# Tensor engine order in the expert pipeline: where the activation transpose of one item sits relative to the up projection of the next

A Trainium2 kernel in raw Bass, reviewed for correctness before it was run.

## The reference

~~~python
import math
import jax, jax.numpy as jnp
from jax import lax
import numpy as np
D_MODEL = 1024
BATCH = 1
SEQ = 512
DEPTH = 1
GRID_W = 64
CTX_LEN = 256
RET_HEADS = 4
RET_DK = D_MODEL // RET_HEADS
RET_DV = 2 * D_MODEL // RET_HEADS
RET_CHUNK = 128
DIFF_DH = 64
DIFF_HEADS = D_MODEL // (2 * DIFF_DH)
DIFF_DV = 2 * DIFF_DH
Q_BLOCK = 128
N_EXPERTS = 32
TOP_K = 4
D_FF = D_MODEL
SWIGLU_LIMIT = 7.0
SWIGLU_ALPHA = 1.702
MOE_BLOCK = 128
ROPE_BASE = 10000.0
EPS = 1e-6
RET_QK_W = RET_HEADS * RET_DK
RET_V_W = RET_HEADS * RET_DV
DIFF_QK_W = DIFF_HEADS * 2 * DIFF_DH
DIFF_V_W = DIFF_HEADS * DIFF_DV
IN_SPLITS = (RET_QK_W, RET_QK_W, RET_V_W, RET_V_W, DIFF_QK_W, DIFF_QK_W, DIFF_V_W, D_MODEL, D_MODEL)
IN_COLS = sum(IN_SPLITS)
kernel_name = "hybrid_retention_diffattn_moe_dit_block"
def _rmsnorm(x, g):
    xf = x.astype(jnp.float32)
    y = xf * lax.rsqrt(jnp.mean(xf * xf, axis=-1, keepdims=True) + EPS)
    return (y * g.astype(jnp.float32)).astype(x.dtype)
def _modulate(h, shift, scale):
    return h * (1.0 + scale) + shift
def _rope_axis(x, pos):
    half = x.shape[-1] // 2
    inv = ROPE_BASE ** (-jnp.arange(half, dtype=jnp.float32) / half)
    ang = pos.astype(jnp.float32)[:, None] * inv[None, :]
    cos, sin = jnp.cos(ang), jnp.sin(ang)
    x1 = x[..., :half].astype(jnp.float32)
    x2 = x[..., half:].astype(jnp.float32)
    return jnp.concatenate([x1 * cos - x2 * sin, x1 * sin + x2 * cos], axis=-1).astype(x.dtype)
def _rope_2d(x, row, col):
    d2 = x.shape[-1] // 2
    return jnp.concatenate([_rope_axis(x[..., :d2], row), _rope_axis(x[..., d2:], col)], axis=-1)
def _project(h, w_in):
    p = h @ w_in
    return jnp.split(p, np.cumsum(IN_SPLITS)[:-1].tolist(), axis=-1)
def _ret_heads(t, d):
    b, l, _ = t.shape
    return t.reshape(b, l, RET_HEADS, d).transpose(0, 2, 1, 3).astype(jnp.float32)
def _retention_scan(q, k, v, log_gamma, s0):
    b, h, l, _ = q.shape
    dv = v.shape[-1]
    n = l // RET_CHUNK
    def chunks(t):
        return t.reshape(b, h, n, RET_CHUNK, t.shape[-1]).transpose(2, 0, 1, 3, 4)
    j = jnp.arange(RET_CHUNK, dtype=jnp.float32)
    diff = j[:, None] - j[None, :]
    lg = log_gamma.astype(jnp.float32)
    decay_in = jnp.where(diff >= 0, jnp.exp(lg[:, None, None] * jnp.maximum(diff, 0.0)), 0.0)
    q_decay = jnp.exp(lg[:, None] * (j + 1.0))[:, :, None]
    k_decay = jnp.exp(lg[:, None] * (RET_CHUNK - 1.0 - j))[:, :, None]
    chunk_decay = jnp.exp(lg * RET_CHUNK)[:, None, None]
    def step(s, qkv):
        qc, kc, vc = qkv
        inner = jnp.einsum('bhid,bhjd->bhij', qc, kc) * decay_in
        o = jnp.einsum('bhij,bhjv->bhiv', inner, vc) + jnp.einsum('bhid,bhdv->bhiv', qc * q_decay, s)
        s = chunk_decay * s + jnp.einsum('bhjd,bhjv->bhdv', kc * k_decay, vc)
        return s, o
    s_fin, o = lax.scan(step, s0, (chunks(q), chunks(k), chunks(v)))
    return o.transpose(1, 2, 0, 3, 4).reshape(b, h, l, dv), s_fin
def _retention_bidir(q, k, v, log_g_fwd, log_g_bwd, s0_fwd, s0_bwd):
    o_f, s_f = _retention_scan(q, k, v, log_g_fwd, s0_fwd)
    flip = lambda t: t[:, :, ::-1]
    o_b, s_b = _retention_scan(flip(q), flip(k), flip(v), log_g_bwd, s0_bwd)
    return o_f + flip(o_b), s_f, s_b
def _diff_qk(t, g, row, col):
    b, l, _ = t.shape
    t = _rmsnorm(t.reshape(b, l, DIFF_HEADS, 2, DIFF_DH), g).transpose(0, 2, 3, 1, 4)
    if row is not None:
        t = _rope_2d(t, row, col)
    return t[:, :, 0], t[:, :, 1]
def _diff_attend(q1, q2, k1, k2, v, lam):
    scale = DIFF_DH ** -0.5
    s1 = jnp.einsum('bhqd,bhkd->bhqk', q1, k1).astype(jnp.float32) * scale
    s2 = jnp.einsum('bhqd,bhkd->bhqk', q2, k2).astype(jnp.float32) * scale
    a = jax.nn.softmax(s1, axis=-1) - lam * jax.nn.softmax(s2, axis=-1)
    return jnp.einsum('bhqk,bhkv->bhqv', a.astype(v.dtype), v)
def _diff_attend_blocks(q1, q2, k1, k2, v, lam):
    b, h, l, dh = q1.shape
    nb = l // Q_BLOCK
    blk = lambda t: t.reshape(b, h, nb, Q_BLOCK, dh).transpose(2, 0, 1, 3, 4)
    o = lax.map(lambda qq: _diff_attend(qq[0], qq[1], k1, k2, v, lam), (blk(q1), blk(q2)))
    return o.transpose(1, 2, 0, 3, 4).reshape(b, h, l, v.shape[-1])
def _moe(h, router_w, router_b, w1, b1, w2, b2):
    b, l, d = h.shape
    xt = h.reshape(-1, d)
    t = xt.shape[0]
    logits = (xt @ router_w + router_b).astype(jnp.float32)
    top_val, top_idx = lax.top_k(logits, TOP_K)
    gate = jax.nn.softmax(top_val, axis=-1)
    p = t * TOP_K
    expert_flat = top_idx.reshape(-1)
    order = jnp.argsort(expert_flat)
    sorted_e = expert_flat[order]
    counts = jnp.bincount(expert_flat, length=N_EXPERTS)
    padded = (counts + MOE_BLOCK - 1) // MOE_BLOCK * MOE_BLOCK
    pad_end = jnp.cumsum(padded)
    pad_start = pad_end - padded
    cnt_start = jnp.cumsum(counts) - counts
    dest = pad_start[sorted_e] + jnp.arange(p, dtype=jnp.int32) - cnt_start[sorted_e]
    n_blocks = -(-p // MOE_BLOCK) + N_EXPERTS
    rows = n_blocks * MOE_BLOCK
    row_tok = jnp.full((rows,), t, dtype=jnp.int32).at[dest].set((order // TOP_K).astype(jnp.int32))
    row_gate = jnp.zeros((rows,), jnp.float32).at[dest].set(gate.reshape(-1)[order])
    block_e = jnp.minimum(jnp.searchsorted(pad_end, jnp.arange(n_blocks) * MOE_BLOCK, side='right'),
                          N_EXPERTS - 1)
    x_pad = jnp.concatenate([xt, jnp.zeros((1, d), xt.dtype)], axis=0)
    xb = x_pad[row_tok].reshape(n_blocks, MOE_BLOCK, d)
    def expert_block(args):
        xblk, e = args
        hh = xblk @ w1[e] + b1[e]
        glu = jnp.minimum(hh[:, :D_FF], SWIGLU_LIMIT)
        lin = jnp.clip(hh[:, D_FF:], -SWIGLU_LIMIT, SWIGLU_LIMIT)
        act = glu * jax.nn.sigmoid(SWIGLU_ALPHA * glu) * (lin + 1.0)
        return act @ w2[e] + b2[e]
    yb = lax.map(expert_block, (xb, block_e)).reshape(rows, d)
    y = jax.ops.segment_sum(yb * row_gate[:, None].astype(yb.dtype), row_tok, num_segments=t + 1)[:t]
    return y.reshape(b, l, d)
def _layer(x, ctx, c, c_ctx, row, col, layer_idx, need_ctx_out,
           norm1_g, norm2_g, w_mod, b_mod, w_in, ret_decay_logit, ret_norm_g,
           diff_q_norm_g, diff_k_norm_g, diff_lambda, diff_norm_g,
           w_br_ret, w_br_diff, w_out, router_w, router_b, exp_w1, exp_b1, exp_w2, exp_b2):
    b, l, d = x.shape
    mod_l = (jax.nn.silu(c) @ w_mod + b_mod)[:, None, :]
    mod_c = (jax.nn.silu(c_ctx) @ w_mod + b_mod)[None, None, :]
    sh_a, sc_a, g_a, sh_f, sc_f, g_f = jnp.split(mod_l, 6, axis=-1)
    csh_a, csc_a, cg_a, csh_f, csc_f, cg_f = jnp.split(mod_c, 6, axis=-1)
    hl = _modulate(_rmsnorm(x, norm1_g), sh_a, sc_a)
    hc = _modulate(_rmsnorm(ctx, norm1_g), csh_a, csc_a)
    rq, rk, rv, rg, dq, dk, dv, ga, gb = _project(hl, w_in)
    crq, crk, crv, crg, cdq, cdk, cdv, cga, cgb = _project(hc, w_in)
    log_g = jax.nn.log_sigmoid(ret_decay_logit.astype(jnp.float32))
    qs = RET_DK ** -0.5
    lq = _rope_2d(_ret_heads(rq, RET_DK) * qs, row, col)
    lk = _rope_2d(_ret_heads(rk, RET_DK), row, col)
    lv = _ret_heads(rv, RET_DV)
    cq = _ret_heads(crq, RET_DK) * qs
    ck = _ret_heads(crk, RET_DK)
    cv = _ret_heads(crv, RET_DV)
    s0 = jnp.zeros((b, RET_HEADS, RET_DK, RET_DV), jnp.float32)
    ret_c, s_f, s_b = _retention_bidir(cq, ck, cv, log_g[0], log_g[1], s0, s0)
    ret_l, _, _ = _retention_bidir(lq, lk, lv, log_g[0], log_g[1], s_f, s_b)
    def ret_branch(o, gate):
        y = _rmsnorm(o, ret_norm_g[:, None, :])
        y = y.transpose(0, 2, 1, 3).reshape(o.shape[0], o.shape[2], RET_V_W).astype(gate.dtype)
        return (y * jax.nn.silu(gate)) @ w_br_ret
    lambda_init = 0.8 - 0.6 * math.exp(-0.3 * layer_idx)
    lp = diff_lambda.astype(jnp.float32)
    lam = jnp.exp(jnp.sum(lp[0] * lp[1])) - jnp.exp(jnp.sum(lp[2] * lp[3])) + lambda_init
    lq1, lq2 = _diff_qk(dq, diff_q_norm_g, row, col)
    lk1, lk2 = _diff_qk(dk, diff_k_norm_g, row, col)
    cq1, cq2 = _diff_qk(cdq, diff_q_norm_g, None, None)
    ck1, ck2 = _diff_qk(cdk, diff_k_norm_g, None, None)
    lvd = dv.reshape(b, l, DIFF_HEADS, DIFF_DV).transpose(0, 2, 1, 3)
    cvd = cdv.reshape(b, ctx.shape[1], DIFF_HEADS, DIFF_DV).transpose(0, 2, 1, 3)
    k1_all = jnp.concatenate([ck1, lk1], axis=2)
    k2_all = jnp.concatenate([ck2, lk2], axis=2)
    v_all = jnp.concatenate([cvd, lvd], axis=2)
    diff_l = _diff_attend_blocks(lq1, lq2, k1_all, k2_all, v_all, lam)
    def diff_branch(o):
        y = _rmsnorm(o, diff_norm_g) * (1.0 - lambda_init)
        y = y.transpose(0, 2, 1, 3).reshape(o.shape[0], o.shape[2], DIFF_V_W)
        return y @ w_br_diff
    def merge(yr, yd, gate_r, gate_d):
        return (jax.nn.sigmoid(gate_r) * yr + jax.nn.sigmoid(gate_d) * yd) @ w_out
    x_new = x + g_a * merge(ret_branch(ret_l, rg), diff_branch(diff_l), ga, gb)
    x_new = x_new + g_f * _moe(_modulate(_rmsnorm(x_new, norm2_g), sh_f, sc_f),
                               router_w, router_b, exp_w1, exp_b1, exp_w2, exp_b2)
    if need_ctx_out:
        diff_c = _diff_attend(cq1, cq2, ck1, ck2, cvd, lam)
        ctx = ctx + cg_a * merge(ret_branch(ret_c, crg), diff_branch(diff_c), cga, cgb)
        ctx = ctx + cg_f * _moe(_modulate(_rmsnorm(ctx, norm2_g), csh_f, csc_f),
                                router_w, router_b, exp_w1, exp_b1, exp_w2, exp_b2)
    return x_new, ctx
def setup_inputs(seed: int = 0) -> dict:
    key = jax.random.key(seed)
    ks = jax.random.split(key, 32)
    f32 = jnp.float32
    nrm = lambda k, shape, s: jax.random.normal(k, shape, f32) * s
    decay_base = jnp.asarray(np.log(2.0 ** (5 + np.arange(RET_HEADS)) - 1.0), f32)
    return {
        "x": nrm(ks[0], (BATCH, SEQ, D_MODEL), 1.0),
        "c": nrm(ks[1], (BATCH, D_MODEL), 1.0),
        "ctx": nrm(ks[2], (BATCH, CTX_LEN, D_MODEL), 1.0),
        "c_ctx": nrm(ks[3], (D_MODEL,), 1.0),
        "norm1_g": 1.0 + nrm(ks[4], (DEPTH, D_MODEL), 0.1),
        "norm2_g": 1.0 + nrm(ks[5], (DEPTH, D_MODEL), 0.1),
        "w_mod": nrm(ks[6], (DEPTH, D_MODEL, 6 * D_MODEL), 0.5 * D_MODEL ** -0.5),
        "b_mod": nrm(ks[7], (DEPTH, 6 * D_MODEL), 0.02),
        "w_in": nrm(ks[8], (DEPTH, D_MODEL, IN_COLS), D_MODEL ** -0.5),
        "ret_decay_logit": decay_base[None, None, :] + nrm(ks[9], (DEPTH, 2, RET_HEADS), 0.1),
        "ret_norm_g": 1.0 + nrm(ks[10], (DEPTH, RET_HEADS, RET_DV), 0.1),
        "diff_q_norm_g": 1.0 + nrm(ks[11], (DEPTH, DIFF_DH), 0.1),
        "diff_k_norm_g": 1.0 + nrm(ks[12], (DEPTH, DIFF_DH), 0.1),
        "diff_lambda": nrm(ks[13], (DEPTH, 4, DIFF_DH), 0.1),
        "diff_norm_g": 1.0 + nrm(ks[14], (DEPTH, DIFF_DV), 0.1),
        "w_br_ret": nrm(ks[15], (DEPTH, RET_V_W, D_MODEL), RET_V_W ** -0.5),
        "w_br_diff": nrm(ks[16], (DEPTH, DIFF_V_W, D_MODEL), DIFF_V_W ** -0.5),
        "w_out": nrm(ks[17], (DEPTH, D_MODEL, D_MODEL), D_MODEL ** -0.5),
        "router_w": nrm(ks[18], (DEPTH, D_MODEL, N_EXPERTS), D_MODEL ** -0.5),
        "router_b": nrm(ks[19], (DEPTH, N_EXPERTS), 0.01),
        "exp_w1": nrm(ks[20], (DEPTH, N_EXPERTS, D_MODEL, 2 * D_FF), D_MODEL ** -0.5),
        "exp_b1": nrm(ks[21], (DEPTH, N_EXPERTS, 2 * D_FF), 0.02),
        "exp_w2": nrm(ks[22], (DEPTH, N_EXPERTS, D_FF, D_MODEL), D_FF ** -0.5),
        "exp_b2": nrm(ks[23], (DEPTH, N_EXPERTS, D_MODEL), 0.02),
    }
def reference(x, c, ctx, c_ctx, norm1_g, norm2_g, w_mod, b_mod, w_in, ret_decay_logit, ret_norm_g,
              diff_q_norm_g, diff_k_norm_g, diff_lambda, diff_norm_g, w_br_ret, w_br_diff, w_out,
              router_w, router_b, exp_w1, exp_b1, exp_w2, exp_b2):
    n_tok = x.shape[1]
    ROWS = n_tok // GRID_W
    row = jnp.repeat(jnp.arange(ROWS, dtype=jnp.int32), GRID_W)
    col = jnp.tile(jnp.arange(GRID_W, dtype=jnp.int32), ROWS)
    for i in range(DEPTH):
        x, ctx = _layer(x, ctx, c, c_ctx, row, col, i, i < DEPTH - 1,
                        norm1_g[i], norm2_g[i], w_mod[i], b_mod[i], w_in[i], ret_decay_logit[i], ret_norm_g[i],
                        diff_q_norm_g[i], diff_k_norm_g[i], diff_lambda[i], diff_norm_g[i],
                        w_br_ret[i], w_br_diff[i], w_out[i], router_w[i], router_b[i],
                        exp_w1[i], exp_b1[i], exp_w2[i], exp_b2[i])
    return x
_drawn_inputs = setup_inputs
def setup_inputs(seed=0):
    import zlib
    import numpy as np
    out = dict(_drawn_inputs(seed))
    spreads = {}
    factors = {'ret_norm_g': 3.147,
     'diff_q_norm_g': 5.822,
     'diff_k_norm_g': 6.012,
     'diff_lambda': 8.0,
     'diff_norm_g': 2.776,
     'router_b': 4.099,
     'exp_b1': 8.0,
     'exp_b2': 8.0}
    for name, (base, spread) in spreads.items():
        noise = np.random.default_rng([zlib.crc32(name.encode()), seed]).standard_normal(out[name].shape)
        drawn = base * np.exp(spread * noise) if base else spread * noise
        out[name] = __import__('jax').numpy.asarray(drawn.astype(out[name].dtype))
    for name, factor in factors.items():
        out[name] = (out[name] * factor).astype(out[name].dtype)
    return out
~~~

## The kernel before

This version passed the check below.

Parts that the change does not touch are left out, as marked.

~~~python
import math
from contextlib import ExitStack
import concourse.bass as bass
from concourse import mybir
F32 = mybir.dt.float32
F32R = mybir.dt.float32r
BF16 = mybir.dt.bfloat16
I32 = mybir.dt.int32
U32 = mybir.dt.uint32
ALU = mybir.AluOpType
ACT = mybir.ActivationFunctionType
AX = mybir.AxisListType
P = 128
D = 1024
KC = D // P
L = 512
LT = L // P
C = 256
CT = C // P
T = L + C
TT = T // P
COL = 512
KH = 4
NRAW = 2
RSLOTS = 4
NSPL = 2
ERAW = 6
ESPL = 6
AHEAD = 2
TURNED_AT, GIVE_AT = 5, 7
RET_HEADS = 4
DK = D // RET_HEADS
DV = 2 * D // RET_HEADS
GRID_W = 64
GRID_H = L // GRID_W
DH = 64
HG = 4
GROUPS = 2
N_EXPERTS = 32
TOP_K = 4
LIMIT = 7.0
ALPHA = 1.702
GLU_TOP = ALPHA * LIMIT / (1.0 + math.exp(-ALPHA * LIMIT))
EPS = 1e-6
LAMBDA_INIT = 0.2
H = P // 2
SLOTS_H = L // H
FULL, REST = divmod(L * TOP_K, (SLOTS_H - 1) * H + 1)
OVER = FULL * (SLOTS_H - 2) + max(0, (REST - 1) // H - 1)
MAX_BLOCKS = N_EXPERTS + OVER
ITEMS = MAX_BLOCKS + 2
WIDE = N_EXPERTS // 2
LAST = N_EXPERTS - 1
NEWS = OVER + 2
FIRST_LATE = N_EXPERTS - 2
# ... lines 56 to 59 left out
RQ, RK, RV, RG, DQ, DKK, DVV, GA, GB = 0, 1024, 2048, 4096, 6144, 7168, 8192, 9216, 10240
MOD_N = 8
MOD_SLOTS = 4
PLAIN = 4
MOD_COLS = (0, 2, 1, 3)
RET0 = 0
RET = (RET0, 0, 0)
HEAD_N = 8
PIECES = 4
PIECE_STEPS = KC + 2
DIFF0 = RET0 + HEAD_N * RET_HEADS
DIFF = (DIFF0, 0, 0)
Q_AT, GA_AT, K_AT, GB_AT = (-2, 10), 2, (6, 14), 18
V_AT, FILL_AT, BR_AT, NEXT_AT = ((K_AT[0] + d, K_AT[1] + d) for d in (2, 4, 6, 8))
# ... lines 74 to 77 left out
FIRST = 8
FIRST_DOWN, LAST_DOWN = (0, 1, 2), (3,)
C_ID = 0
C_TRI = C_ID + P
C_WIN = C_TRI + P
WIN = 2 * L - P
C_ROPE_R = C_WIN + WIN
C_ROPE_D = C_ROPE_R + 2 * GRID_H + 2 * GRID_W
C_IOTA = C_ROPE_D + LT * 2 * DH
C_TOK = C_IOTA + N_EXPERTS
C_THR = C_TOK + LT
C_CODE = C_THR + 1
C_EXP = C_CODE + 1
C_EYE3 = C_EXP + 1
N_CONST = C_EYE3 + N_EXPERTS
A_WORDS = 17920
A_XT, A_X, A_SQ, A_MOD, A_BMOD = 0, 6144, 12288, 13824, 15872
A_RAWQK = 0
A_QT, A_KT, A_V, A_GATE, A_DEC, A_TMP = 3072, 4096, 5632, 8704, 10752, 12288
A_ACC = A_WORDS - 4096
A_PROB = 0
A_AT = 3072
A_OY, A_DV, A_DQT, A_DKT = 4608, 5632, 8704, 10752
A_ACC2 = 0
A_XN = 4096
A_GFB, A_GAB, A_A2B, A_SH2B = 8192, 9216, 10240, 11264
A_H2T = 0
A_HT = 12288
A_BSRC = 2048
A_GAP = 13312
A_RT = 15872
A_EW = 10240
A_PICK, A_SLOTS = 14336, 15360
A_XG, A_Y, A_GS, A_TH, A_AC = 0, 1024, 14848, 3072, 9216
A_SPLIT = (A_XN, A_BSRC), (A_XN + 2048, A_RT)
MOD_A = 2 * D // COL
V_BANKS = (5, 6, 7, 0, 1, 2)
G_BANKS = (3, 4, 5, 6)
QK_BANKS = (1, 2, 3, 4)
# ... lines 117 to 120 left out
Q_BANKS = ((1, 2, 3, 4), (5, 6, 0, 7))
K_BANKS = ((5, 6, 7, 0, 1, 2), (5, 6, 7, 0, 1, 2))
TURN_BANKS = ((3, 4), (3, 4))
GA_BANKS = (5, 6, 7, 0, 1, 2, 3, 4)
GB_BANKS = (5, 6, 0, 7, 4, 5, 6, 7)
V_SEQ = ((3, 4, 5, 0, 1, 2), (3, 4, 5, 0, 1, 2))
DONE_HEAD = 10
DONE_HEADS = DONE_HEAD * RET_HEADS
PT_SLOTS = 4
QK_OUTS, ROPES = 8, 7
DONE_Q, DONE_K, DONE_V = ((DONE_HEADS + a, DONE_HEADS + b) for a, b in ((0, 13), (3, 16), (8, 21)))
DONE_OUT = DONE_HEADS + 26
OUT_PART = ((0, 1), (0, 0), (1, 0), (1, 1))
OUT_RAW = (2, 0, 1, 3)
# ... lines 135 to 138 left out
TURN_CUTS = ((0, COL), (COL, T))
def at(i, per, k):
    return i * per + k
def chunk(i, j):
    return j if isinstance(i, int) and i == 0 else i * MOE_N - (MOE_N - FIRST) + j
def rounds(i, j):
    first = (j if isinstance(i, int) and i == 0 else j - (MOE_N - FIRST)) % ERAW
    before = (first < MOD_SLOTS) + (first + MOD_SLOTS < MOD_N) + (first in OUT_RAW[::3])
    if isinstance(i, int) and i == 0:
        return before + j // ERAW
    return i * (MOE_N // ERAW) + before + (j - (MOE_N - FIRST)) // ERAW
def act_bank(i, hf):
    return 6 + hf if isinstance(i, int) and i == 0 else hf
def raw_slot(i, j):
    return j % ERAW if isinstance(i, int) and i == 0 else (j - (MOE_N - FIRST)) % ERAW
class Steps:
    def __init__(self, eng, sem, base=0):
# ... lines 156 to 173 left out
def build(nc, a, scratch):
    mod_d, h2_d, list_d, acc_d, accr_d = scratch
    ctx = ExitStack()
    with ctx:
        def sb(name, shape, dt=F32):
            return ctx.enter_context(nc.sbuf_tensor(name, shape, dt))
        def sem(name):
            return ctx.enter_context(nc.semaphore(name))
# ... lines 182 to 230 left out
        ps = ctx.enter_context(nc.psum_tensor("ps", [P, 8, 512], F32))
# ... lines 232 to 359 left out
        sel2_used = sem("sel2_used")
        glu_done = sem("glu_done")
        act_done = sem("act_done")
        moe_step = sem("moe_step")
        act_turned = sem("act_turned")
        act_hi = sem("act_hi")
# ... lines 366 to 460 left out
        def _(sp):
            def load(src, base, per, i, j, cols=COL):
                m = base - RET0 + j - NRAW + 1
                if isinstance(i, int) and per * i + base - RET0 + j < NRAW:
                    if per * i + base - RET0 + j:
                        sp.wait_ge(mod_lo, MOD_SLOTS + 1 - PLAIN)
# ... lines 467 to 577 left out
            def one(e):
                return slice(e, e + 1) if isinstance(e, int) else bass.ds(e, 1)
            def load_w1(e, i, j):
                if isinstance(i, int) and i == 0 and j < RSLOTS:
                    sp.wait_ge(hi_made, OUT0 - RET0 + OUT_RAW.index(j) + 1)
                    sp.wait_ge(lo_made, OUT0 - RET0 + OUT_RAW.index(j) + 1)
                elif not (isinstance(i, int) and i == 0) or j >= ERAW:
                    sp.wait_ge(e_lo, chunk(i, j) - ERAW + 1)
                sp.dma_start(e_raw[raw_slot(i, j)], a["exp_w1"][one(e), j * P:(j + 1) * P, :].rearrange(
# ... lines 587 to 635 left out
        def _(pool):
# ... lines 637 to 687 left out
            PD = LT + TT + LT
# ... lines 689 to 766 left out
            def rows_of(i, place, half, buf):
                m = H if half else P
                if not isinstance(i, int) or i > 1:
                    pool.wait_ge(y_added, i * 16 - 16)
                    hold()
                if buf is None:
                    if not isinstance(i, int) or i > FIRST_LATE:
                        pool.tensor_copy(cur[0:H, :], soon[0:H, :]).then_inc(cur_ready, 1)
                        pool.wait_ge(cur_ready, i)
# ... lines 776 to 789 left out
            def item(i, half_b, half, half2, buf_b, buf):
                place = place_of(i, half)
                place2 = place_of(i + 2, half2)
                if not isinstance(i, int) or i > 1:
                    scatter(i - 2, half_b, buf_b)
                next_gather(i, place2, i * 2 if buf is None else i + 1, half2)
# ... lines 796 to 832 left out
        def _(act):
            def hi(base, per, i, j):
                s = j % NRAW
                if not (isinstance(i, int) and per * i + base + j - RET0 < NSPL):
                    act.wait_ge(w_used, at(i, per, base - RET0 + j - NSPL + 1))
                act.wait_ge(raw_loaded[s], at(i, 16 * per // NRAW, 16 * (base // NRAW + j // NRAW + 1)))
# ... lines 839 to 905 left out
            NQ, NU = LT + TT, LT * HG
# ... lines 907 to 1129 left out
            def hi_e(i, j):
                if isinstance(i, int) and i == 0 and j < ESPL:
                    act.wait_ge(tile_done, DONE_OUT + 2 * LT)
                    if j == KH:
# ... lines 1134 to 1150 left out
            def one_hot(to, i):
                e = i if isinstance(i, int) and i < 2 else act.value_load(
                    items_i[0:1, bass.ds(i + ITEMS, 1)], min_val=0, max_val=N_EXPERTS - 1)
                col = slice(C_EYE3 + e, C_EYE3 + e + 1) if isinstance(e, int) else bass.ds(e + C_EYE3, 1)
                return act.activation(to, cst[:, col].broadcast_to((P, P)), ACT.Copy)
            def write_sel(i):
                if not (isinstance(i, int) and i == 0):
                    act.wait_ge(sel_used, i)
                one_hot(sel, i).then_inc(sel_ready, 1)
            def write_sel2(i):
                if not (isinstance(i, int) and i == 0):
                    act.wait_ge(sel2_used, i)
                one_hot(sel2, i).then_inc(sel2_ready, 1)
            def glu(i):
                act.wait_ge(e_used, chunk(i, FIRST - 1) + 1)
                act.activation(F(A_GS, D), psf[:, 2 * COL:4 * COL], ACT.Silu, scale=ALPHA).then_inc(glu_done, 1)
            def glu_half(n):
                act.wait_ge(up_full, n * 2 + 1)
                act.activation(F(A_GS, D)[0:H], psf[0:H, 2 * COL:4 * COL], ACT.Silu, scale=ALPHA).then_inc(glu_done, 1)
            def act_high(i, half, halves=(0, 1)):
                m = H if half else P
# ... lines 1172 to 1181 left out
            def lower_y(i):
                act.wait_ge(e_used, chunk(i + 1, MOE_N - 1) + 1)
                act.activation(low_banks[:, 0:2, :], ps[H:P, 6:8, :], ACT.Copy).then_inc(y_low, 1)
            def item(i, half_b, half_a, half, half_n, n=None):
                for j in range(AHEAD, TURNED_AT):
                    hi_e(i, j)
                if half_b:
                    lower_y(i - 2)
                act_high(i - 1, half_a)
                if not (isinstance(i, int) and i == 1):
                    write_sel2(i - 1)
                for j in range(TURNED_AT, MOE_N):
# ... lines 1194 to 1276 left out
        def _(dve):
            V = nc.vector
# ... lines 1279 to 1567 left out
            NQ, NU = LT + TT, LT * HG
# ... lines 1569 to 1845 left out
            def lo_e(i, j):
                s = raw_slot(i, j)
                dve.wait_ge(e_hi, chunk(i, j) + 1)
                dve.wait_ge(e_loaded[s], rounds(i, j) * 16 + 16)
                if isinstance(i, int) and i == 0 and j == KH + 1:
                    dve.wait_ge(listed, 16 * LT * TOP_K)
                V.tensor_tensor(e_wlo[s], e_raw[s], e_whi[s].bitcast(F32),
# ... lines 1853 to 1859 left out
            E = N_EXPERTS
# ... lines 1861 to 1969 left out
            def activate(i, between):
                dve.wait_ge(e_used, chunk(i, FIRST - 1) + 1)
                V.tensor_scalar(ac, psf[:, 4 * COL:6 * COL], 1.0 - LIMIT, 1.0 + LIMIT, ALU.max,
                                ALU.min).then_inc(moe_step, 1)
                between()
                dve.wait_ge(glu_done, i + 1)
                dve.wait_ge(moe_step, i + 1)
                V.scalar_tensor_tensor(out=ac, in0=gs, scalar=GLU_TOP, in1=ac, op0=ALU.min,
                                       op1=ALU.mult).then_inc(act_done, 1)
            def activate_half(i, n, between):
                dve.wait_ge(up_full, n * 2 + 2)
                V.tensor_scalar(ac[0:H], psf[0:H, 4 * COL:6 * COL], 1.0 - LIMIT, 1.0 + LIMIT, ALU.max,
                                ALU.min).then_inc(moe_step, 1)
                between()
                dve.wait_ge(glu_done, i + 1)
                dve.wait_ge(moe_step, i + 1)
                V.scalar_tensor_tensor(out=ac[0:H], in0=gs[0:H], scalar=GLU_TOP, in1=ac[0:H], op0=ALU.min,
                                       op1=ALU.mult).then_inc(act_done, 1)
# ... lines 1988 to 1996 left out
            def give_y(i, last, buf):
                dve.wait_ge(cur_ready, i + 1)
                if not isinstance(i, int) or i:
                    dve.wait_ge(y_added, i * 16)
                dve.wait_ge(e_used, last + 1)
# ... lines 2002 to 2004 left out
            def give_half(i, n, buf):
                dve.wait_ge(cur_ready, i + 1)
                if buf is not None:
                    dve.wait_ge(y_added, i * 16)
                dve.wait_ge(y_full, n)
                scale = (cur if buf is None else cur_of[buf])[0:H, 1:2].bitcast(F32)
                V.scalar_tensor_tensor(out=F(A_Y, D)[0:H], in0=psf[0:H, 6 * COL:8 * COL], scalar=scale,
                                       in1=F(A_GFB, D)[0:H], op0=ALU.mult, op1=ALU.mult).then_inc(y_out, 1)
            def item(i, half_b, half_a, half, half_n, buf_b, n=None, n_b=None):
                for j in range(AHEAD, TURNED_AT):
                    lo_e(i, j)
                act_low(i - 1, half_a)
                for j in range(TURNED_AT, GIVE_AT):
                    lo_e(i, j)
                if half_b:
                    give_half(i - 2, n_b, buf_b)
                elif not isinstance(i, int) or i > 1:
                    give_y(i - 2, chunk(i - 1, MOE_N - 1), buf_b)
                for j in range(GIVE_AT, MOE_N):
# ... lines 2024 to 2079 left out
        def _(pe):
# ... lines 2081 to 2314 left out
            NQ, NU = LT + TT, LT * HG
# ... lines 2316 to 2463 left out
                for c in range(4):
                    k = 4 * q + c
                    last = pe.transpose(ps[:, n, c * P:(c + 1) * P], F(A_XN, LT, D)[:, t, k * P:(k + 1) * P], ident)
                last.then_inc(h2_turned, 1)
            def shift_product():
                pe.wait_ge(s_const, 16 * 11)
                pe.wait_ge(rw_loaded, 32)
                for k in range(KC):
                    last = mm(ps[:, 6, 0:N_EXPERTS], mcols[:, 1, k:k + 1].broadcast_to((P, P)), rw[:, k, :],
                              k == 0, k == KC - 1)
                last.then_inc(lg_done, 1)
            def logits(t, q):
                pe.wait_ge(h2_out, 2 * t + q + 1)
                for k in range(4 * q, 4 * q + 4):
                    last = mm(ps[:, 2 * t, 0:N_EXPERTS], F(A_H2T, 2, KC, P)[:, t % 2, k, :], rw[:, k, :],
                              k == 0, k == KC - 1)
                if q:
                    last.then_inc(lg_done, 1)
            def places(t):
                pe.wait_ge(m_ready, t + 1)
                o = ps[:, 2 * t, 64:64 + N_EXPERTS]
                if t:
                    mm(o, allone, earlier[:, t, :], True, False)
                mm(o, tri, mask3[:, t, 0:32], t == 0, True).then_inc(pos_done, 1)
            def keep_busy(n, bank=5):
                for _ in range(n):
                    mm(ps[:, bank, 0:2 * P], ident, cst[:, C_ID:C_ID + 2 * P], True, True)
            def first_rows(t):
                pe.wait_ge(pick_ready, t + 1)
                for e in range(2):
                    last = mm(ps[:, 1, 4 * e:4 * e + 4], pick[:, t, e, :], dense[:, t, 0:4], t == 0 and e == 0,
                              t == LT - 1 and e == 1, True)
                if t == LT - 1:
                    last.then_inc(route_step, 1)
            for t in range(2):
                for c in (1, 0):
                    out_part(t, c, 0)
            for t in range(2):
                for c in range(2):
                    out_part(t, c, 1)
            pe.wait_ge(gg_tanh, 2 * KC)
            pe.wait_ge(ones_made, 1)
            out_part(2, 0, 0)
            shift_product()
            turn_rows(0, 0)
            turn_rows(0, 1)
            out_part(2, 0, 1)
            pe.wait_ge(mod_vec, 3)
            logits(0, 0)
            logits(0, 1)
            out_part(2, 1, 0)
            turn_rows(1, 0)
            turn_rows(1, 1)
            out_part(2, 1, 1)
            logits(1, 0)
            logits(1, 1)
            out_part(3, 0, 0)
            places(0)
            turn_rows(2, 0)
            out_part(3, 0, 1)
            places(1)
            turn_rows(2, 1)
            out_part(3, 1, 0)
            logits(2, 0)
            logits(2, 1)
            turn_rows(3, 0)
            first_rows(0)
            out_part(3, 1, 1)
            first_rows(1)
            logits(3, 0)
            places(2)
            turn_rows(3, 1)
            keep_busy(2)
            logits(3, 1)
            keep_busy(3)
            first_rows(2)
            places(3)
            keep_busy(2)
            first_rows(3)
            E = N_EXPERTS
            pe.wait_ge(m_ready, LT)
            for t in range(LT):
                mm(ps[:, 3, E:2 * E], allone, mask3[:, t, :], t == 0, t == LT - 1)
            for t in range(LT):
                last = mm(ps[0:E, 3, 0:1], mask3[:, t, :], ones[:, 0:1], t == 0, t == LT - 1)
            last.then_inc(route_step, 1)
            keep_busy(1)
            pe.wait_ge(flag_ready, 1)
            expert, n_more, parts = cst[0:E, C_EXP:C_EXP + 1], small[0:E, 6:7], small[0:E, 10:11]
            at_rank, valid, part_no = (rank_rows[0:E, k, 0:m] for k, m in ((3, E), (4, NEWS), (5, NEWS)))
            mm(ps[0:1, 3, 3 * E:4 * E], expert, at_rank, True, True)
            mm(ps[0:E, 3, 2 * E:2 * E + 1], tri[0:E, 0:E], n_more, True, True).then_inc(route_step, 1)
            keep_busy(1)
            pe.wait_ge(flag_ready, 2)
            mm(ps[0:1, 3, 4 * E:4 * E + NEWS], expert, valid, True, False)
            mm(ps[0:1, 3, 4 * E:4 * E + NEWS], parts, part_no, False, True)
            mm(ps[0:1, 3, 5 * E:5 * E + NEWS], expert, valid, True, True)
            mm(ps[0:1, 3, 6 * E:6 * E + 1], n_more, ones[0:E, 0:1], True, True).then_inc(route_step, 1)
            xthi = yhi[:, 0:2, :].rearrange("p a (k n) -> p (a k) n", n=P)
            xtlo = yhi[:, 2:4, :].rearrange("p a (k n) -> p (a k) n", n=P)
            acthi = ylo[:, 0:2, :].rearrange("p a (k n) -> p (a k) n", n=P)
            actlo = ylo[:, 2:4, :].rearrange("p a (k n) -> p (a k) n", n=P)
            def hold():
                pe.sem_inc(tick, 1)
            def turn_x(half=False):
                m = H if half else P
                for q in range(2):
                    for c in range(4):
                        k = 4 * q + c
                        last = pe.transpose(ps[:, q, c * m:(c + 1) * m], F(A_XG, D)[0:m, k * P:(k + 1) * P],
                                            ident[0:m, 0:m])
                    last.then_inc(xt_turned, 1)
            def turn_act(i, half=False):
                m = H if half else P
                if isinstance(i, int) and i == 0:
                    keep_busy(4, act_bank(i, 0))
                pe.wait_ge(act_done, i + 1)
                for hf in range(2):
                    if not (isinstance(i, int) and i == 0):
                        pe.wait_ge(xt_lo, i * 2 + 3 + hf)
                    if half:
                        hold()
                    for c in range(4):
                        last = pe.transpose(ps[:, act_bank(i, hf), c * m:(c + 1) * m],
                                            F(A_AC, 2, COL)[0:m, hf, c * P:(c + 1) * P], ident[0:m, 0:m])
                    last.then_inc(act_turned, 1)
            def add_bias(one_hot, o, part, table, half):
                r = slice(part * H, part * H + H)
                m = H if half else P
                return mm(o[0:m, :], one_hot[r, 0:m], table[r], False, False, True)
            def up(i, half=False, between=None):
                pe.wait_ge(e_lo, chunk(i, 0) + 1)
                late = isinstance(i, int) and i == 0
                for kk in range(KC):
                    if kk:
                        pe.wait_ge(e_lo, chunk(i, kk) + 1)
                    if late and kk == KH:
                        pe.wait_ge(xt_lo, 2)
                        pe.wait_ge(bias_lo, 2)
                    for b in range(4):
                        o = ps[:, 2 + b, :]
                        cols = slice(b * COL, (b + 1) * COL)
                        wh, wl = e_whi[raw_slot(i, kk)][:, cols], e_wlo[raw_slot(i, kk)][:, cols]
                        mm(o, xthi[:, kk, :], wh, kk == 0, False)
                        last = mm(o, xthi[:, kk, :], wl, False, half and kk == KC - 1)
                        if not half:
                            last = mm(o, xtlo[:, kk, :], wh, False, kk == KC - 1)
                    last.then_inc(e_used, 1)
                    if kk == KH:
                        pe.wait_ge(sel_ready, i + 1)
                        hold()
                        for b in range(4):
                            last = add_bias(sel, ps[:, 2 + b, :], b // 2, bias[b % 2], half)
                        last.then_inc(sel_used, 1)
                    if between:
                        between(kk)
            def down_chunk(s, kk, o, c, half):
                q = kk % 2
                cols = slice(q * D + c * COL, q * D + (c + 1) * COL)
                wh, wl = e_whi[s][:, cols], e_wlo[s][:, cols]
                mm(o, acthi[:, kk, :], wh, kk == 0, False)
                last = mm(o, acthi[:, kk, :], wl, False, half and kk == KC - 1)
                if not half:
                    last = mm(o, actlo[:, kk, :], wh, False, kk == KC - 1)
                return last
            def down(i, at_i, half, chunks):
                if 0 in chunks:
                    pe.wait_ge(act_lo, i * 2 + 2)
                    pe.wait_ge(y_out, i + 1)
                    if isinstance(i, int) and i == 0:
                        pe.wait_ge(b2_lo, 1)
                for k in chunks:
                    j = FIRST + k
                    pe.wait_ge(e_lo, chunk(at_i, j) + 1)
                    for q in range(2):
                        for c in range(2):
                            last = down_chunk(raw_slot(at_i, j), 2 * k + q, ps[:, 6 + c, :], c, half)
                    last.then_inc(e_used, 1)
                    if k == 0:
                        pe.wait_ge(sel2_ready, i + 1)
                        hold()
                        for c in range(2):
                            last = add_bias(sel2, ps[:, 6 + c, :], c, bias2, half)
                        last.then_inc(sel2_used, 1)
            def add_low(o, low):
                return mm(o, fold[H:P, :], low, False, True, True)
            def fold_up(n):
                for c in range(2):
                    pe.wait_ge(up_low, n * 2 + c + 1)
                    for b in (2 * c, 2 * c + 1):
                        last = add_low(ps[:, 2 + b, :], low_bank[b])
                    last.then_inc(up_full, 1)
            def fold_y(n):
                pe.wait_ge(y_low, n)
                for c in range(2):
                    last = add_low(ps[:, 6 + c, :], low_bank[c])
                last.then_inc(y_full, 1)
            def item(i, half_b, half_a, half, half_n, n=None, n_b=None):
                if not (isinstance(i, int) and i == 1):
                    down(i - 2, i - 1, half_b, LAST_DOWN)
                    turn_act(i - 1, half_a)
                def fold_before(kk):
                    if half_b and kk == 2:
                        fold_y(n_b)
                up(i, half, fold_before)
                pe.wait_ge(gathered, i * 16 + 32)
                pe.wait_ge(act_lo, i * 2)
                if half_n:
                    hold()
                turn_x(half_n)
                down(i - 1, i, half_a, FIRST_DOWN[:1])
                if half:
                    fold_up(n)
                down(i - 1, i, half_a, FIRST_DOWN[1:])
            def item_at(i):
                item(i, *(narrow(i + d) for d in range(-2, 2)), nth(i), nth(i - 2) + 1 + WIDE)
            pe.wait_ge(route_ready, LT)
            pe.wait_ge(dense_ready, LT)
            pe.wait_ge(items_ready, 1)
            pe.wait_ge(items_ready, 2)
            keep_busy(3)
            pe.wait_ge(gathered, 16)
            turn_x()
            keep_busy(2)
            pe.wait_ge(xt_lo, 1)
            up(0)
            pe.wait_ge(gathered, 32)
            turn_x()
            turn_act(0)
            pe.wait_ge(xt_lo, 4)
            pe.sem_inc(y_full, WIDE)
            item_at(1)
            pe.wait_ge(ones_made, 7)
            item_at(2)
            with pe.Fori(1, WIDE - 2) as p:
                item(p * 2 + 1, False, True, False, True)
                item(p * 2 + 2, True, False, True, False, p, p + WIDE)
            for i in range(LAST - 2, LAST + 1):
                item_at(i)
            n_items = pe.value_load(count_i[0:1, 0:1], min_val=N_EXPERTS, max_val=MAX_BLOCKS)
            end = pe.value_load(count_i[0:1, 1:2], min_val=N_EXPERTS - 1, max_val=MAX_BLOCKS - 1)
            def last_down():
                down(end - 1, end, True, LAST_DOWN)
                turn_act(end, True)
                for k, c in ((0, 0), (0, 1), (1, 0), (1, 1), (2, 0), (3, 0), (2, 1), (3, 1)):
                    if c == 0:
                        if k % 2 == 0:
                            pe.wait_ge(act_lo, end * 2 + k // 2 + 1)
                        pe.wait_ge(e_lo, chunk(end + 1, k) + 1)
                    for q in range(2):
                        last = down_chunk(raw_slot(end + 1, k), 2 * k + q, ps[:, 2 + c, :], c, True)
                    if k == MOE_N - FIRST - 1:
                        last.then_inc(half_summed, 1)
                    if k == 0:
                        if c == 0:
                            pe.wait_ge(sel2_ready, end + 1)
                            hold()
                        add_bias(sel2, ps[:, 2 + c, :], c, bias2, True)
                    if (k, c) == (0, 1):
                        fold_y(end)
                    if (k, c) == (2, 1):
                        pe.wait_ge(half_low, 1)
                        add_low(ps[:, 2, :], low_bank[2]).then_inc(half_full, 1)
                pe.wait_ge(half_low, 2)
                add_low(ps[:, 3, :], low_bank[3]).then_inc(half_full, 1)
            extra_blocks(pe, n_items, lambda i: item(i, True, True, True, True, i - WIDE, i - 1), last_down)
_INS = {
    "x": (L, D), "c": (1, D), "ctx": (C, D), "c_ctx": (D,), "norm1_g": (1, D), "norm2_g": (1, D),
    "w_mod": (D, 6 * D), "b_mod": (1, 6 * D), "w_in": (D, 11 * D), "ret_decay_logit": (1, 8),
    "ret_norm_g": (RET_HEADS, DV), "diff_q_norm_g": (1, DH), "diff_k_norm_g": (1, DH),
    "diff_lambda": (1, 4 * DH), "diff_norm_g": (1, 2 * DH), "w_br_ret": (2 * D, D), "w_br_diff": (D, D),
    "w_out": (D, D), "router_w": (D, N_EXPERTS), "router_b": (1, N_EXPERTS),
    "exp_w1": (N_EXPERTS, D, 2 * D), "exp_b1": (N_EXPERTS, 2 * D),
    "exp_w2": (N_EXPERTS, D, D), "exp_b2": (N_EXPERTS, D),
}
def constants(np):
    c = np.zeros((P, N_CONST), np.float32)
    p = np.arange(P)
    c[:, C_ID:C_ID + P] = np.eye(P)
    c[:, C_TRI:C_TRI + P] = p[:, None] < p[None, :]
    c[:, C_WIN:C_WIN + WIN] = np.arange(WIN)[None, :] - (L - P) - p[:, None]
    def angles(half, pos):
        inv = np.float32(10000.0) ** (-np.arange(half, dtype=np.float32) / np.float32(half))
        return pos.astype(np.float32)[None, :] * inv.astype(np.float32)[:, None]
    sign = np.where(p < 64, 1.0, -1.0)[:, None]
    o = C_ROPE_R
    for n in (GRID_H, GRID_W):
        ang = angles(DK // 4, np.arange(n))[p % (DK // 4)].astype(np.float64)
        c[:, o:o + n] = np.cos(ang)
        c[:, o + n:o + 2 * n] = sign * np.sin(ang)
        o += 2 * n
    for t in range(LT):
        tok = t * P + p
        tab = np.zeros((P, 2, 2, 2, 16))
        for ax, pos in enumerate((tok // GRID_W, tok % GRID_W)):
            ang = angles(DH // 4, pos).T.astype(np.float64)
            for s in range(2):
                tab[:, 0, ax, s] = np.cos(ang)
                tab[:, 1, ax, s] = np.sin(ang) * (-1.0 if s == 0 else 1.0)
        c[:, C_ROPE_D + t * 2 * DH:C_ROPE_D + (t + 1) * 2 * DH] = tab.reshape(P, 2 * DH)
        c[:, C_TOK + t] = tok
    c[:, C_IOTA:C_IOTA + N_EXPERTS] = np.arange(N_EXPERTS)[None, :]
    c[:, C_THR] = P * (p // 32 + 1)
    c[:, C_CODE] = p + 32
    c[:, C_EXP] = p % 32
    c[:, C_EYE3:C_EYE3 + N_EXPERTS] = (p % 32)[:, None] == np.arange(32)[None, :]
    return c
def kernel(**inputs):
    import numpy as np
    import concourse.bacc as bacc
    from concourse.bass_utils import run_bass_kernel_spmd
    nc = bacc.Bacc("TRN2", target_bir_lowering=False, num_devices=1)
    arrays, aps = {}, {}
    for name, shape in _INS.items():
        arrays[f"in_{name}"] = np.ascontiguousarray(np.asarray(inputs[name]).reshape(shape))
        aps[name] = nc.dram_tensor(f"in_{name}", shape, F32, kind="ExternalInput").ap()
    arrays["in_consts"] = constants(np)
    aps["consts"] = nc.dram_tensor("in_consts", (P, N_CONST), F32, kind="ExternalInput").ap()
    aps["out"] = nc.dram_tensor("out_x", (L, D), F32, kind="ExternalOutput").ap()
    scratch = (
        nc.dram_tensor("mod_rows_d", (2, 6 * D), F32, kind="Internal").ap(),
        nc.dram_tensor("h2_d", (L + P, D), F32, kind="Internal").ap(),
        nc.dram_tensor("list_d", (L * N_EXPERTS, 2), I32, kind="Internal").ap(),
        nc.dram_tensor("acc_d", (L + P, D), F32, kind="Internal").ap(),
        nc.dram_tensor("accr_d", (P, 4096), F32, kind="Internal").ap(),
    )
    build(nc, aps, scratch)
    r = run_bass_kernel_spmd(nc, [arrays], core_ids=[0])
    return r.results[0]["out_x"].reshape(1, L, D)
~~~

## The change

The change hides the latency of the gated activation behind matmul work. The transpose of item i-1's activation no longer runs before the up projection of item i; it is issued after that projection's first weight chunk, so the tensor engine has twelve matmuls (eight for a narrow item) to run while the vector engine finishes its last product. The up projection reuses PSUM banks 2 to 5, so the engine now waits for `glu_done` and `moe_step`, which mark the end of the two reads of those banks, in place of the later `act_done`.

~~~diff
--- before.py
+++ after.py
@@ -2660,10 +2660,13 @@
                 last.then_inc(y_full, 1)
             def item(i, half_b, half_a, half, half_n, n=None, n_b=None):
                 if not (isinstance(i, int) and i == 1):
                     down(i - 2, i - 1, half_b, LAST_DOWN)
-                    turn_act(i - 1, half_a)
+                    pe.wait_ge(glu_done, i)
+                    pe.wait_ge(moe_step, i)
                 def fold_before(kk):
+                    if kk == 0 and not (isinstance(i, int) and i == 1):
+                        turn_act(i - 1, half_a)
                     if half_b and kk == 2:
                         fold_y(n_b)
                 up(i, half, fold_before)
                 pe.wait_ge(gathered, i * 16 + 32)
~~~

## The check

The check is the build for the chip, then a run in the instruction-level simulator with its race detector on. The run must end, and the outputs must be finite and agree with the reference within bounds. The ways it can end:

A. it passes
B. a data race: two accesses to the same memory (SBUF, PSUM or DRAM) that nothing orders, a PSUM bank conflict among them
C. a semaphore race: a wait that different increments can meet, or an increment or clear that is not ordered with a wait and can change what the wait sees
D. deadlock or hang: instructions wait on each other for ever, whether the build finds the cycle, the simulator stops, or the run times out
E. NaN or inf turns up in an output or on the way
F. wrong values: finite, but they differ from the reference by more than the check allows
G. a read of memory that was never written or still holds another tile's data, or an access out of bounds
H. the build refuses the kernel: no space, an operand or instruction that the hardware rules do not allow, or a check of the builder such as low-precision accumulation
I. the chip stops the program with an error

## The review, before the run

**What moved.** For i ≥ 2 the old order was `down(..., LAST_DOWN)`, `turn_act(i - 1)`, `up(i)`. The new order is `down`, waits on `glu_done` and `moe_step`, chunk 0 of `up(i)`, `turn_act(i - 1)`, chunks 1 to 7. Item 1 is excluded in both places, and its transpose still runs in the prologue.

**PSUM banks 2 to 5.** `up(i)` chunk 0 overwrites them with `kk == 0`.
- Their last readers are `glu(i-1)` on banks 2 and 3 and the `tensor_scalar` of `activate(i-1)` on banks 4 and 5.
- Each increments its semaphore once per item, in the whole and half forms alike. A count of i therefore covers items 0 to i-1.
- For half items, the `up_low` copies precede `fold_up`, which precedes both reads. Safe.

**PSUM banks 0 and 1.** `turn_act` still waits on `pe.wait_ge(xt_lo, i * 2 + 3 + hf)` before writing. Transposing there while accumulation is open in banks 2 to 5 is sound, because the Trainium skill's PSUM page limits a first-matmul clear to the bank written.

**`ac` and `gs`.** The next writers wait for `e_used` of chunk 7, or for `up_full`. Both still follow the transpose in PE order. Safe.

**`acthi`/`actlo`.** `act_high(i-1)` follows the transpose, which still follows `LAST_DOWN` of item i-2. Safe.

**Deadlock.**
- `act_done` already implied both new waits, so they are no stronger.
- Chunk 0 needs `e_lo >= chunk(i,0)+1`. Chunks 0 and 1 are converted ahead, before `act_high(i-1)` and `act_low(i-1)`, which sit after chunk 4.
- Nothing needed for chunk 0 depends on `act_turned`. `fold_y` at `kk == 2` needs only `lower_y`, which precedes `act_high`.

**Half transposes.** The `hold()` before the 64-row loads moves with `turn_act`.

**`xthi`/`xtlo`, the place that deserves the least trust.**
- Chunk 0 of `up(i)` reads `xthi[:, 0, :]`, and for whole items also `xtlo[:, 0, :]`. These are item i's split input, written after `turn_x` in item i-1.
- Their completion is `xt_lo`, two increments per item. Chunk 0 of item i needs `xt_lo >= 2i+1`. For i = 2 that is 5, and chunks 4 to 7 need 6.
- `up` itself waits on `xt_lo` only when `late`, which means i = 0. Item 0 has `pe.wait_ge(xt_lo, 1)` before it, and item 1 has `pe.wait_ge(xt_lo, 4)`.
- From item 2 on, the only such waits were inside `turn_act(i-1)`: (i-1)*2+3 = 2i+1 and 2i+2. They looked like bank guards but also ordered the split input before the projection. They now come after chunk 0 has read it.

**Can another wait replace it?**
- `moe_step >= i` is raised by the first instruction of `activate(i-1)`. In a whole item that instruction can start when `up(i-1)` ends, before `turn_x` has filled banks 0 and 1.
- `glu_done` has the same early trigger.
- `e_lo >= chunk(i,0)+1` covers it for chunk 0 only if the vector engine runs `lo_e(i,0)` after the first half of item i's input split. That tail of the vector `item` is not shown.
- `AHEAD = 2` argues against it. If those two conversions came last in the item, they could simply open the next item's loop; taking them ahead suggests that at least one of them runs before or among the activation and split work. By semaphore counts alone, `lo_e(i,0)` could also start as soon as chunk `(i-1, 6)` is used, before `up(i-1)` ends.
- The explicit `xt_lo, 4` before item 1 suggests that `e_lo` did not cover the split there.

In time, the four down chunks probably let the split finish first, so values may well come out right. The race detector asks for an ordering, and the visible code leaves none between the split's writes and chunk 0's reads.

**Numerics, shapes and dtypes** are unchanged. The waits take `i` as an expression, as other waits in these loops do.

Chances: A 0.33, B 0.59, C 0.02, D 0.02, E 0.005, F 0.02, G 0.005, H 0.01, I 0.0.

Forecast: B.

## The result

The version failed with a data race.

~~~text
RaceCondition: Single-core race (core 0)
READ(yhi) without proper synchronization with prior op WRITE(yhi) which is Activation instruction #525, but this READ is only synchronized with Activation instructions through #524.
Prior Instruction I-3076 : ACT Activation wait:S[xt_turned]>=5 out=[dt.float32r@yhi_set:[[2048, 128], [128, 4], [1, 64]]] in=[dt.float32@ps_set:[[4096, 128], [1, 256]], 0, 1, 0] func=ActivationFunctionType.Copy  update:S[xt_hi]++1
Current Instruction I-13076 :  PE Matmult wait:S[e_lo]>=21 out=[dt.float32@ps_set+1024:[[4096, 128], [1, 512]]] in=[dt.float32r@hhi_set:[[6144, 128], [1, 512]], dt.float32r@yhi_set:[[2048, 128], [1, 128]]] start_tensor_calc=True stop_tensor_calc=False tile_size=(128, 128) tile_position=(0, 0) 
~~~

## The repair

A later version passed the same check. Against the failing version:

~~~diff
--- before.py
+++ after.py
@@ -2657,18 +2657,19 @@
                 pe.wait_ge(y_low, n)
                 for c in range(2):
                     last = add_low(ps[:, 6 + c, :], low_bank[c])
                 last.then_inc(y_full, 1)
             def item(i, half_b, half_a, half, half_n, n=None, n_b=None):
                 if not (isinstance(i, int) and i == 1):
                     down(i - 2, i - 1, half_b, LAST_DOWN)
                     pe.wait_ge(glu_done, i)
                     pe.wait_ge(moe_step, i)
+                    pe.wait_ge(xt_lo, i * 2 + 2)
                 def fold_before(kk):
                     if kk == 0 and not (isinstance(i, int) and i == 1):
                         turn_act(i - 1, half_a)
                     if half_b and kk == 2:
                         fold_y(n_b)
                 up(i, half, fold_before)
                 pe.wait_ge(gathered, i * 16 + 32)
                 pe.wait_ge(act_lo, i * 2)
                 if half_n:
~~~

## Why

**The fault.** The diff moved `turn_act(i - 1, half_a)` behind the first weight chunk of `up(i)`. That call held the wait that ordered the split input before the projection:

- `pe.wait_ge(xt_lo, i * 2 + 3 + hf)`, called with i-1, asks for 2i+1 and then 2i+2.
- `up` has its own `pe.wait_ge(xt_lo, 2)` only under `late`, which is item 0.
- Item 1 is covered by `pe.wait_ge(xt_lo, 4)` in the prologue.

From item 2 on, the waits in `turn_act` were the only printed `xt_lo` waits in front of `up(i)` that count item i's own input. After the move, chunk 0 reads `xthi[:, 0, :]`, which is part of `yhi`, before they execute.

**The message, counted out.**

- The reader waits for `S[e_lo]>=21`. `up` waits for `chunk(i, 0) + 1`. `FIRST` is 8, and the down chunks run from 0 to 3, so `MOE_N` is 12 and `chunk(2, 0)` is 24 - 4 = 20. The read is therefore chunk 0 of item 2.
- Its output `ps+1024` is bank 2, and `start_tensor_calc=True` is `kk == 0`. This is `mm(o, xthi[:, kk, :], wh, kk == 0, False)` with b = 0.
- The writer waits for `S[xt_turned]>=5`. `turn_x` raises `xt_turned` twice per call. The two prologue calls give 1 to 4, and the call in `item_at(1)` gives 5 and 6. Count 5 is the first half of item 2's input.
- The writer copies four blocks of 64 columns out of 256 PSUM columns. That is the 64-row form, which fits a narrow item 2.

In the tensor engine's order, `turn_x` for item 2 comes first. The four down chunks of item 0 follow (three issued in `item_at(1)`, the last in `item_at(2)`), then the two new waits, then chunk 0 of `up(2)`. Nothing there waits for ScalarE to finish the copy.

The checker says the read is ordered only after Activation #524, and the copy is #525. So neither `glu_done >= 2`, `moe_step >= 2` nor `e_lo >= 21` reaches the copy. Which instruction #524 is cannot be told from the message.

**The repair.** One line, `pe.wait_ge(xt_lo, i * 2 + 2)`, stands before `up(i)`. For item 2 it waits for 6, the same count the old `turn_act(1)` ended on. `xt_lo` rises twice per item, so 2i+2 means that both halves of item i's input are split. That covers chunks 0 to 7 on every later trip.

This is a cure. It places a real wait on the split's completion before the first read, and the repaired version passed. The reported copy itself raises `xt_hi`; `xt_lo` covers it through the low split, whose code is not printed. The line gives back the ordering without undoing the move, because `turn_act` still follows chunk 0. Inside `item`, its own `xt_lo` waits are now already met.

The waits on `glu_done` and `moe_step` are the same in both versions. By the code they protect banks 2 to 5, which `up(i)` could otherwise overwrite while the gated activation was still reading them. They have nothing to do with this race.

**Not settled.** The run stopped at the first report. By the code, later narrow items that follow a whole item have the same gap; none was reported. The vector and scalar code that writes the split is mostly left out, so the exact `xt_lo` increments are inferred from the waits. A weaker wait of 2i+1 before chunk 0 would cover what chunk 0 reads and leave 2i+2 to the waits in `turn_act`; not run.

## On a chip

It could do harm: the matmul could read item 1's old columns of `yhi` and put a wrong partial sum into item 2, with nothing to report it. The Trainium skill's "Trainium Architecture — The Big Picture" states that engines run in parallel and are ordered only by semaphores. Whether the four down chunks in between usually give the copy enough time is not shown.

## The review in hindsight

The review named the cause and chose the right letter. The deciding step was to ask what the moved waits had protected besides their apparent target: "They looked like bank guards but also ordered the split input before the projection." It put numbers on this for item 2 (5 for chunk 0, 6 for chunks 4 to 7), and the message then reported chunk 0 of item 2.

It also tested `moe_step`, `glu_done` and `e_lo` as substitutes. `moe_step` and `glu_done` were set aside by their printed triggers: in a whole item the instructions that raise them wait only for the end of `up(i-1)`, before `turn_x`. Where the split sits relative to them in the scalar and vector programs is not printed; the message shows that for item 2 neither covers the copy. For `e_lo` it said that the relevant part of the vector engine's loop was not printed, and argued from `AHEAD = 2` and from the explicit `pe.wait_ge(xt_lo, 4)` before item 1. That inference was indirect; the checker's "only synchronized with Activation instructions through #524" confirms its conclusion for item 2, that `e_lo` does not cover the split there, though not the guessed place of the conversions.

## What to carry to other kernels

When a call is moved later, list every wait inside it and ask which later instructions lived off that wait, not only which ones the call itself needed. A wait that guards a buffer about to be overwritten may also be the only proof that another engine has finished writing what the next instructions read. For each read that now comes earlier, name the wait that covers its producer, and count its value for the first trip that lost its guard.
